# A change to a kernel

A Trainium2 kernel in Tile for eight cores. Each change is traced through the code before it is run; then its result is given, and at the end why.

## The inputs

From the reference program:

~~~python
D_MODEL = 1024
BATCH = 1
SEQ = 512
DEPTH = 2
CHUNK = 64
HEAD_DIM = 64
RET_HEADS = 6
SB_HEADS = 6
GLA_HEADS = 4
RET_W = RET_HEADS * HEAD_DIM
SB_W = SB_HEADS * HEAD_DIM
GLA_W = GLA_HEADS * HEAD_DIM
GLA_GATE_RANK = 16
GLA_TAU = 16.0
D_FF = 2816
FFN_CONV = 3
SB_BLOCK = 128
ROPE_BASE = 10000.0
EPS = 1e-6
IN_COLS = 4 * RET_W + 3 * SB_W + 4 * GLA_W + GLA_GATE_RANK
kernel_name = "hybrid_retention_stickbreak_gla_convffn"
_drawn_inputs = setup_float32
def setup_float32(seed: int = 0) -> dict:
    key = jax.random.key(0)
    ks = jax.random.split(key, 20)
    f32 = jnp.float32
    nrm = lambda k, shape, sc: jax.random.normal(k, shape, f32) * sc
    L, D = DEPTH, D_MODEL
    return {
        "x": nrm(ks[0], (BATCH, SEQ, D), 1.0),
        "c": nrm(ks[1], (BATCH, D), 1.0),
        "ada_w": nrm(ks[2], (L, D, 6 * D), 0.5 * D ** -0.5),
        "ada_b": nrm(ks[3], (L, 6 * D), 0.02),
        "pre_mix_g": 1.0 + nrm(ks[4], (L, D), 0.05),
        "post_mix_g": 1.0 + nrm(ks[5], (L, D), 0.05),
        "w_in": nrm(ks[6], (L, D, IN_COLS), D ** -0.5),
        "gla_w2": nrm(ks[7], (L, GLA_GATE_RANK, GLA_W), GLA_GATE_RANK ** -0.5),
        "gla_b": nrm(ks[8], (L, GLA_W), 0.1),
        "ret_norm_g": 1.0 + nrm(ks[9], (L, RET_W), 0.05),
        "gla_norm_g": 1.0 + nrm(ks[10], (L, GLA_W), 0.05),
        "w_out": nrm(ks[11], (L, D, D), D ** -0.5),
        "pre_ffn_g": 1.0 + nrm(ks[12], (L, D), 0.05),
        "post_ffn_g": 1.0 + nrm(ks[13], (L, D), 0.05),
        "w_up": nrm(ks[14], (L, D, 2 * D_FF), D ** -0.5),
        "conv_w": nrm(ks[15], (L, FFN_CONV, D_FF), FFN_CONV ** -0.5),
        "conv_b": nrm(ks[16], (L, D_FF), 0.02),
        "w_down": nrm(ks[17], (L, D_FF, D), D_FF ** -0.5),
    }
def setup_float32(seed=0):
    import zlib
    import numpy as np
    out = dict(_drawn_inputs(seed))
    spreads = {}
    factors = {'gla_b': 6.36,
     'ret_norm_g': 4.789,
     'gla_norm_g': 5.187,
     'post_ffn_g': 2.82,
     'conv_b': 7.504}
    for name, (base, spread) in spreads.items():
        noise = np.random.default_rng([zlib.crc32(name.encode()), seed]).standard_normal(out[name].shape)
        drawn = base * np.exp(spread * noise) if base else spread * noise
        out[name] = __import__('jax').numpy.asarray(drawn.astype(out[name].dtype))
    for name, factor in factors.items():
        out[name] = (out[name] * factor).astype(out[name].dtype)
    return out
def setup_inputs():
    return {k: jnp.asarray(v).astype(jnp.bfloat16) for k, v in setup_float32(0).items()}
~~~

## The kernel

This version passes the check below. Parts that the changes do not touch are left out, as marked.

~~~python
import numpy as np
import ml_dtypes
from contextlib import ExitStack
import concourse.bass as bass
from concourse import mybir
BF = mybir.dt.bfloat16
F32 = mybir.dt.float32
AF = mybir.ActivationFunctionType
OP = mybir.AluOpType
AX = mybir.AxisListType
G8 = [list(range(8))]
EPS = 1e-6
BIG = float(2.0 ** 60)
CORES = ("core_a", "core_b", "hbm")
NLE = "natural_log_exp_and_others"
def input_shard_spec():
    return {
        "conv_w": (None, None, CORES),
        "conv_b": (None, CORES),
    }
def _bf(a):
    return np.ascontiguousarray(a).astype(ml_dtypes.bfloat16)
def _tables():
    cos = np.ones((8, 128, 512), np.float32)
    sin = np.zeros((8, 128, 512), np.float32)
    fl = np.zeros((8, 128, 12), np.float32)
# ... lines 27 to 30 left out
    for r in range(8):
        if r < 6:
            cos[r, 0:32], cos[r, 32:64] = c, c
            sin[r, 0:32], sin[r, 32:64] = s, -s
            fl[r, 0:64, 1] = np.log1p(-(2.0 ** (-5.0 - r)))
            fl[r, :, 2] = -1.0 / 64
            fl[r, :, 3] = 1.0
            fl[r, 64:, 3] = 0.125
            fl[r, :, 7] = 1.0
# ... lines 40 to 45 left out
        else:
            fl[r, :, 0] = -1.0 / 16
            fl[r, :, 3] = 1.0
            fl[r, :, 4] = 1.0
            fl[r, :, 6] = 1.0
# ... lines 51 to 59 left out
    same = (i[:, None] // 64) == (i[None, :] // 64)
    mats = np.zeros((128, 5, 128), np.float32)
# ... lines 62 to 67 left out
    wide = np.zeros((128, 3, 512), np.float32)
    wide[:, 0, 0:256] = np.tile((i[:, None] % 64) <= j[None, :], (1, 4))
    wide[:, 0, 256:512] = np.tile((i[:, None] % 64) > j[None, :], (1, 4))
    wide[:, 1] = np.tile(np.where(i[:, None] >= i[None, :], -30000.0, 0.0), (1, 4))
# ... lines 72 to 77 left out
def kernel(tc, ins, outs):
    with tc.manual_schedule(engines={mybir.EngineType.Activation, mybir.EngineType.DVE, mybir.EngineType.PE,
                                     mybir.EngineType.SP}):
        _body(tc, ins, outs)
def _body(tc, ins, outs):
# ... lines 83 to 94 left out
    with ExitStack() as es:
        cp = es.enter_context(tc.sbuf_pool(name="const", bufs=1))
        wp = es.enter_context(tc.sbuf_pool(name="wts", bufs=1))
        sp = es.enter_context(tc.sbuf_pool(name="work", bufs=1))
        pp = es.enter_context(tc.psum_pool(name="ps", bufs=6))
        pw = es.enter_context(tc.psum_pool(name="psw", bufs=1))
        dp = es.enter_context(tc.tile_pool(name="dr", bufs=1, space=bass.MemoryType.DRAM))
        xf = wp.tile([128, 4, 1024], BF, name="xf", tag="wd0")
        xsq = wp.tile([128, 2, 1024], BF, name="xsq", tag="wd1")
        mats = cp.tile([128, 5, 128], BF, name="mats")
        for i in range(4):
            sy.dma_start(out=xf[:, i, :], in_=ins["x"][0, 128 * i:128 * i + 128, :])
            if i == 0:
                smalls = cp.tile([96, 128], BF, name="smalls")
# ... lines 109 to 115 left out
        Y = sy.snap(((pid + 2) // 8) * pid * 64)
# ... lines 117 to 122 left out
        def ps(name, dt=F32, shape=None):
            return pp.tile(shape or [128, 512], dt, name=name, tag="b")
        def wb(name, shape=None):
            return sp.tile(shape or [128, 512], BF, name=name, tag="b", bufs=18)
        def wf(name, shape=None):
            return sp.tile(shape or [128, 512], F32, name=name, tag="f", bufs=5)
        def sm(name, shape, bufs=2, dt=F32):
            return sp.tile(shape, dt, name=name, tag=name, bufs=bufs)
        def after(ins_, on):
            tc.add_manual_dep(ins_.ins, on.ins.name, mybir.DependencyInfo(mybir.DependencyClass.Sync, mybir.DependencyReason.DATA),
                              reason="keeps out of the way of the exchanges")
# ... lines 134 to 136 left out
        def ld(**kw):
            d = sy.dma_start(**kw)
            if len(hist) >= 4:
                after(d, hist[-4])
            hist.append(d)
            return d
        s.preload_act_table_set("silu_and_others")
        ADA = {}
        def load_ada(key, l, c0, n, tag):
            a = ADA[key] = wp.tile([128, 8, n], BF, name=f"ada{key}", tag=tag)
            step = 4 if n < 768 else 2
            return [ld(out=a[:, k:k + step, :], in_=ins["ada_w"][l, 128 * k:128 * (k + step), bass.ds(c0, n)].rearrange("(k p) n -> p k n", p=128))
                    for k in range(0, 8, step)][0]
# ... lines 150 to 154 left out
        fl = cp.tile([128, 12], F32, name="fl")
        sy.dma_start(out=fl[:], in_=d_fl[bass.ds(pid, 1)].rearrange("o p f -> p (o f)"))
        f32c = cp.tile([128, 256], F32, name="f32c")
        xin = sp.tile([128, 512], BF, name="xin", tag="b", bufs=18)
        W = [dict(wi=wp.tile([128, 8, 544], BF, name=f"wi{l}", tag=f"wi{l}")) for l in range(2)]
        def col(a, b):
            return P64 + a + isg * b + Y
        def load_in(l, part):
            wi = W[l]["wi"]
            src = ins["w_in"][l]
            first = None
            if part == 0:
                first = sy.dma_start(out=wi[:, :, 512:528], in_=src[:, 3712:3728].rearrange("(k p) n -> p k n", p=128))
            for j, d in (((2, 128), (3, 192), (0, 0), (1, 64)), ((6, 384), (7, 448)), ((4, 256), (5, 320)))[part]:
                dm = sy.dma_start(out=wi[:, :, d:d + 64], in_=src[:, bass.ds(col(*offs[j]), 64)].rearrange("(k p) n -> p k n", p=128))
                first = first or dm
            return first
        def load_out(l):
            wo = W[l]["wo"] = wp.tile([128, 8, 1024], BF, name=f"wo{l}", tag=f"wo{l}")
            src = ins["w_out"][l]
            first = None
            for q in range(2):
                d = ld(out=wo[0:64, 3 * q:3 * q + 3, :], in_=src[192 * q:192 * q + 192, :].rearrange("(r p) n -> p r n", p=64))
                first = first or d
                ld(out=wo[64:128, 3 * q:3 * q + 3, :], in_=src[384 + 192 * q:384 + 192 * q + 192, :].rearrange("(r p) n -> p r n", p=64))
            ld(out=wo[:, 6:8, :], in_=src[768:1024, :].rearrange("(r p) n -> p r n", p=128))
            return first
        def load_up(l):
            wu = W[l]["wu"] = wp.tile([128, 8, 704], BF, name=f"wu{l}", tag=f"wu{l}")
            src = ins["w_up"][l]
            first = None
            for k in range(0, 8, 4):
                for z in range(2):
                    d = ld(out=wu[:, k:k + 4, 352 * z:352 * z + 352],
                                 in_=src[k * 128:(k + 4) * 128, bass.ds(p352 + 2816 * z, 352)].rearrange("(k p) n -> p k n", p=128))
                    first = first or d
            return first
        def load_down(l, i, lo=0, hi=8):
            src = ins["w_down"][l].rearrange("(r q) n -> q r n", q=352)
            rows = 128 if i < 2 else 96
            if lo == 0:
                W[l]["wd", i] = wp.tile([128, 8, 1024], BF, name=f"wd{i}", tag=f"wd{i}")
            w = W[l]["wd", i]
            return [ld(out=w[0:rows, q:q + 1, :], in_=src[128 * i:128 * i + rows, q:q + 1, :]) for q in range(lo, hi)][0]
        for l in range(2):
            g.memset(W[l]["wi"][:, :, 528:544], 0.0)
        cosb = cp.tile([128, 512], BF, name="cosb")
        sinb = cp.tile([128, 512], BF, name="sinb")
        wide = cp.tile([128, 3, 512], BF, name="wide")
        cvt = cp.tile([128, 192], BF, name="cvt")
        gcols = cp.tile([128, 2, 4], BF, name="gcols")
        v.memset(gcols[:], 0.0)
        w2 = cp.tile([128, 2, 128], BF, name="w2")
        v.memset(w2[:], 0.0)
        convr = cp.tile([8, 352], BF, name="convr")
# ... lines 210 to 217 left out
        def small_loads(on):
            ds = []
            for l in range(2):
                ds.append(g.dma_start(out=gcols[0:64, l, 1:2], in_=ins["ret_norm_g"][l, bass.ds(greto, 64)].rearrange("(p o) -> p o", o=1)))
                ds.append(g.dma_start(out=gcols[:, l, 2:3], in_=ins["gla_norm_g"][l, bass.ds(gglao, 128)].rearrange("(p o) -> p o", o=1)))
            for l in range(2):
                ds.append(g.dma_start(out=convr[4 * l:4 * l + 3, :], in_=ins["conv_w"][l]))
                ds.append(g.dma_start(out=convr[4 * l + 3:4 * l + 4, :], in_=ins["conv_b"][l:l + 1, :]))
            for d in ds:
                after(d, on)
        def loads_s(on):
            after(sy.dma_start(out=wide[:], in_=d_wide[:]), on)
            load_in(0, 1)
            load_ada("0b", 0, p512 + 2048, 512, "wd2")
            sy.dma_start(out=cosb[:], in_=d_cos[bass.ds(pid, 1)].rearrange("o p f -> p (o f)"))
            sy.dma_start(out=sinb[:], in_=d_sin[bass.ds(pid, 1)].rearrange("o p f -> p (o f)"))
            sy.dma_start(out=cvt[:], in_=d_cv[bass.ds(pid, 1)].rearrange("o p f -> p (o f)"))
            load_in(0, 2)
            sy.dma_start(out=f32c[:], in_=d_f32c[:])
            for h in range(2):
                sy.dma_start(out=xin[64 * h:64 * h + 64, :], in_=ins["x"][0, bass.ds(P64, 64), 512 * h:512 * h + 512])
        ident, perm, triU, ones, blk = (mats[:, n, :] for n in range(5))
        pairm = f32c[:, 0:128]
        epsb = cp.tile([128, 1], F32, name="epsb")
        v.memset(epsb[:], EPS)
        one64 = cp.tile([128, 64], BF, name="one64")
        v.memset(one64[:], 1.0)
        vm = cp.tile([128, 4, 2, 2, 64], BF, name="vm")
        v.memset(vm[:], 0.0)
        qPz = [cp.tile([128, 512], BF, name=f"qP{z}") for z in range(2)]
        for z in range(2):
            v.memset(qPz[z][:], 0.0)
        acs = cp.tile([128, 8], F32, name="acs")
        v.memset(acs[:], 0.0)
        Brow = cp.tile([128, 3, 1024], BF, name="Brow")
        v.memset(Brow[:], 0.0)
        def mods_local(key, n, ab):
            pm = ps("pm")
            for k in range(8):
                for i in range(n):
                    t.matmul(pm[:, i:i + 1], lhsT=ADA[key][:, k, 128 * i:128 * i + 128], rhs=sc[:, k:k + 1],
                             start=(k == 0 and i == 0), stop=(k == 7), skip_group_check=True)
            ml = cp.tile([128, n], F32, name=f"ml{key}")
            anchor[0] = v.tensor_tensor(ml[:], pm[:, 0:n], ab, OP.add)
            return ml
        def mods_gather(key, l, part0, n, ml):
            mr = cp.tile([128, 8, n], F32, name=f"mr{key}")
            with tc.collective(replica_groups=G8, shared_outs=[mr[:]], sems=1) as cc:
                inc = cc.remote_dma_broadcast_einops(mr[:], ml[:], remote_sem=cc.sems[0], repeat="R p c -> S p R c")
                cc.wait_inc(cc.sems[0], inc, acquire=[mr[:]])
            flat = mr[:].rearrange("p a b -> p (a b)")
            return {(l, part0 + i): flat[:, 8 * i:8 * i + 8] for i in range(n)}
        def warm(n):
            w = pw.tile([128, 2, 512], F32, name="warm", tag="w")
            for _ in range(n):
                t.matmul(w[:, 0, :], lhsT=ident, rhs=mats[:, 0:4, :], start=True, stop=True, skip_group_check=True)
        sc = cp.tile([128, 8], BF, name="sc")
        ssx = sm("ssx", [128, 4], 1)
        rx = sm("rx0", [128, 4], 1)
        gT = cp.tile([128, 4, 2, 8], F32, name="gT")
        adab = cp.tile([128, 2, 6], F32, name="adab")
        def square(i):
            if i % 2 == 0:
                s.activation(xsq[:, 0, :], xf[:, i, :], AF.Square, accum_out=ssx[:, i:i + 1])
            else:
                v.scalar_tensor_tensor(xsq[:, 1, :], xf[:, i, :], 1.0, xf[:, i, :], OP.mult, OP.mult, accum_out=ssx[:, i:i + 1])
# ... lines 284 to 295 left out
        dgx = cp.tile([128, 4, 128], BF, name="dgx")
# ... lines 297 to 299 left out
        KT = [(i, 2 * b + h, 4 * h + 2 * i + b) for i in range(2) for b in range(2) for h in range(2)]
        rows_d = {}
        def rows_a(M, l):
            names = [("G", 0, 0), ("A", 0, 1), ("G", 0, 1), ("B", 0, 1)] if l == 0 else \
                    [("A", 1, 0), ("A", 1, 1), ("G", 1, 0), ("G", 1, 1), ("B", 1, 0), ("B", 1, 1)]
            stack = cp.tile([128, len(names), 8], F32, name=f"stk{l}")
            for q, (kind, _, j) in enumerate(names):
                if kind == "A":
                    v.scalar_tensor_tensor(stack[:, q, :], M[l, 3 * j + 1], 1.0, gT[:, 2 * j, l, :], OP.add, OP.mult)
                elif kind == "B":
                    v.tensor_copy(stack[:, q, :], M[l, 3 * j])
                else:
                    v.tensor_tensor(stack[:, q, :], M[l, 3 * j + 2], gT[:, 2 * j + 1, l, :], OP.mult)
            return stack, names, l
        def rows_b(e, stack, names, l):
            n = len(names) * 8
            nr = sum(key[0] != "B" for key in names)
            nb = len(names) - nr
            pr = ps("pr")
            t.transpose(pr[0:n, 0:128], stack[:].rearrange("p a b -> p (a b)"), f32c[:, 128:256])
            rb = cp.tile([n, 128], BF, name=f"rb{l}")
            v.tensor_copy(rb[:], pr[0:n, 0:128])
            db = dp.tile([n, 128], BF, name=f"db{l}")
            e.dma_start(out=db[:], in_=rb[:])
            tl = cp.tile([128, nr, 512], BF, name=f"rows{l}")
            for h in range(2):
                src = db[0:8 * nr, :].rearrange("(q e) p -> q e p", e=8)[:, 4 * h:4 * h + 4, :].rearrange("q e p -> q (e p)")
                e.dma_start(out=tl[64 * h:64 * h + 64], in_=src.unsqueeze(0).broadcast_to([64, nr, 512]))
            slot = 0 if l == 0 else 1
            e.dma_start(out=Brow[0:1, slot:slot + nb, :].rearrange("o a b -> o (a b)"),
                        in_=db[8 * nr:n, :].rearrange("a b -> (a b)").unsqueeze(0))
            for q, key in enumerate(names):
                rows_d[key] = tl[:, q, :] if q < nr else slot + q - nr
        def hn_tiles():
            return [sp.tile([128, 8, 4, 64], BF, name=f"hn{i}", tag=f"hn{i}", bufs=1) for i in range(2)]
        M = mods_gather("0a", 0, 0, 2, ml0)
        after(load_in(0, 0), anchor[0])
        A0 = cp.tile([128, 8], F32, name="A0")
        v.scalar_tensor_tensor(A0[:], M[0, 1], 1.0, gT[:, 0, 0, :], OP.add, OP.mult)
        B0 = cp.tile([128, 8], F32, name="B0")
# ... lines 340 to 342 left out
        hn = hn_tiles()
# ... lines 344 to 353 left out
        blkc = cp.tile([128, 128], BF, name="blkc")
        gnorm = cp.tile([128, 2], F32, name="gnorm")
        nglab = cp.tile([128, 2], F32, name="nglab")
        v.tensor_scalar(nglab[:], gcols[:, :, 0], -1.0, None, OP.mult)
        v.tensor_scalar(blkc[:], blk, fl[:, 11:12], None, OP.mult)
        x = sp.tile([128, 512], F32, name="xo", tag="xo", bufs=2)
        sx = sm("sx", [128, 1])
        cw = cp.tile([128, 3, 8], F32, name="cw")
        def gate_norms():
            for l in range(2):
                tmp = cp.tile([128, 1], F32, name=f"gtmp{l}")
                v.tensor_scalar(tmp[:], gcols[:, l, 2:3], fl[:, 6:7], None, OP.mult)
                v.scalar_tensor_tensor(gnorm[:, l:l + 1], gcols[:, l, 1:2], fl[:, 5:6], tmp[:], OP.mult, OP.add)
# ... lines 367 to 380 left out
        def post(py, x, sx, l, j, nxt):
# ... lines 382 to 384 left out
            if nxt is not None:
                A = rows_d[("A",) + nxt]
# ... lines 387 to 434 left out
            with tc.collective(replica_groups=G8, shared_outs=[h_[:] for h_ in hn], sems=2) as cc:
                for i in range(2):
# ... lines 437 to 444 left out
                    hl = sp.tile([128, 4, 64], BF, name=f"hl{i}", tag=f"hl{i}", bufs=2)
# ... lines 446 to 452 left out
            xo = sp.tile([128, 512], F32, name="xo", tag="xo", bufs=2)
            v.scalar_tensor_tensor(xo[:], u[:], r[:], x[:], OP.mult, OP.add)
            return xo, sx2, hn
        MM = dict(start=False, stop=False, skip_group_check=True)
        def mixer(hn, l, loads):
            wi = W[l]["wi"]
            pgl, pk, pq = ps("pgl"), ps("pk"), ps("pq")
            def glm(m):
                for j in range(4):
                    n = 4 * m + j
                    i, q, k = KT[n]
                    t.matmul(pgl[32 * j:32 * j + 32, :], lhsT=wi[:, k, 512:544], rhs=hn[i][:, :, q, :],
                             start=(m == 0), stop=(m == 1), tile_position=(0, 32 * j))
            def pm(p, c0, lo, hi):
                for n in range(lo, hi):
                    i, q, k = KT[n]
                    t.matmul(p[:], lhsT=wi[:, k, c0:c0 + 128], rhs=hn[i][:, :, q, :], start=(n == 0), stop=(n == 7))
            glm(0)
            pm(pk, 128, 0, 4)
            pm(pq, 0, 0, 4)
            glm(1)
            gl = wb("gl")
            glc = s.copy(gl[:], pgl[:])
            loads(0, gate[0] or glc)
            pm(pk, 128, 4, 8)
            pga = ps("pga")
            t.matmul(pga[:], lhsT=w2[:, l, :], rhs=gl[:], start=True, stop=True)
            pm(pq, 0, 4, 8)
            spg = wf("spg")
            s.activation(spg[:], pga[:], AF.Softplus, scale=-1.0, bias=nglab[:, l:l + 1])
            kb = wb("kb")
            s.copy(kb[:], pk[:])
            qb = wb("qb")
            s.activation(qb[:], pq[:], AF.Copy, scale=fl[:, 3:4])
            la = wf("la")
            v.tensor_scalar(la[:], spg[:], fl[:, 0:1], fl[:, 1:2], OP.mult, OP.add)
            bc = wf("bc", [128, 8, 64])
            v.tensor_tensor_scan(bc[:].rearrange("p a b -> p (a b)"), wide[:, 2, :], la[:], 0.0, OP.mult, OP.add)
            bm = wf("bm", [128, 8, 64])
            v.tensor_tensor(bm[:], bc[:], bc[:, :, 31:32].broadcast_to([128, 8, 64]), OP.subtract)
            v.tensor_scalar(bm[:], bm[:], 40.0, -40.0, OP.min, OP.max)
            ac = sm("ac", [128, 7], 1)
            g.tensor_tensor(ac[:], bc[:, 1:8, 31], bc[:, 0:7, 31], OP.subtract)
            g.tensor_tensor(ac[:], ac[:], bc[:, 0:7, 63], OP.add)
            pvf = ps("pvf")
            pm(pvf, 384, 0, 3)
            zD, zA, zB = ps("zD"), ps("zA"), ps("zB")
            Q, K = qb[64:128, :], kb[64:128, :]
            t.matmul(zD[:], lhsT=ident, rhs=wide[:, 1, :], start=True, stop=False, skip_group_check=True)
# ... lines 502 to 504 left out
            t.matmul(zA[:, 384:512], lhsT=K[:, 256:384], rhs=Q[:, 384:512], **MM)
            t.matmul(zB[:, 0:256], lhsT=K[:, 128:256], rhs=Q[:, 256:512], start=True, stop=False, skip_group_check=True)
            sD, sA, sB = wb("sD"), wb("sA"), wb("sB", [128, 256])
            s.activation(sD[:], zD[:], AF.Softplus)
            s.activation(sA[:], zA[:], AF.Softplus)
            s.activation(sB[:], zB[:, 0:256], AF.Softplus)
            def rot_c(src, name):
                c1, s1 = wb(name + "c"), wb(name + "s")
                v.tensor_tensor(c1[:], src[:], cosb[:], OP.mult)
                g.tensor_tensor(s1[:], src[:], sinb[:], OP.mult)
                return c1, s1
            def rot_p(cs, name):
                p = ps(name + "p")
                t.matmul(p[:], lhsT=ident, rhs=cs[0][:], start=True, stop=False)
                t.matmul(p[:], lhsT=perm, rhs=cs[1][:], start=False, stop=True)
                return p
            def rot(src, name):
                return rot_p(rot_c(src, name), name)
            s.preload_act_table_set(NLE)
            if l == 0:
                ml0b = mods_local("0b", 4, adab[:, 0, 2:6])
            pm(pvf, 384, 3, 8)
            if l == 0:
                M.update(mods_gather("0b", 0, 2, 4, ml0b))
            krp = rot(kb, "kr")
            qrc = rot_c(qb, "qr")
            vf = wb("vf")
            v.tensor_copy(vf[:], pvf[:])
            pv = pw.tile([128, 4, 256], F32, name="pv", tag="w")
            for tt in range(4):
                t.matmul(pv[:, tt, 0:192], lhsT=vf[:, 128 * tt:128 * tt + 128], rhs=cvt[:], start=True, stop=True, skip_group_check=True)
            qrp = rot_p(qrc, "qr")
            EP, EN = wb("EP"), wb("EN")
            bmf = bm[:].rearrange("p a b -> p (a b)")
            s.activation(EN[:], bmf, AF.Exp, scale=-1.0)
            s.activation(acs[:, 0:7], ac[:], AF.Exp)
            Ar = wb("Ar", [128, 64, 8])
            g.tensor_copy(Ar[:], acs[:].unsqueeze(1).broadcast_to([128, 64, 8]))
            s.activation(EP[:], bmf, AF.Exp)
            def mul(a, b, name):
                o = wb(name)
                v.tensor_tensor(o[:], a[:], b[:], OP.mult)
                return o
            t.matmul(zD[:], lhsT=triU, rhs=sD[:], **MM)
            t.matmul(zA[:], lhsT=triU, rhs=sA[:], **MM)
            t.matmul(zA[:, 0:384], lhsT=ones, rhs=sD[:, 128:512], **MM)
            t.matmul(zA[:, 128:384], lhsT=ones, rhs=sB[:], **MM)
            t.matmul(zA[:, 256:384], lhsT=ones, rhs=sA[:, 384:512], **MM)
            t.matmul(zA[:, 384:512], lhsT=ones, rhs=sD[:, 384:512], **MM)
            aD, aA, aB = wb("aD"), wb("aA"), wb("aB", [128, 256])
            s.activation(aD[:], zD[:], AF.Exp)
            qr = wb("qr")
            s.copy(qr[:], qrp[:])
            s.activation(aA[:], zA[:], AF.Exp)
            kN = mul(krp, EN, "kN")
            vb = wb("vb", [128, 4, 128])
            vsb = wb("vsb", [128, 4, 64])
            v.tensor_copy(vb[:], pv[:, :, 0:128])
            for h in range(2):
                g.tensor_copy(vm[64 * h:64 * h + 64, :, :, h, :], vb[64 * h:64 * h + 64, :, :].rearrange("p a (b c) -> p a b c", b=2))
            kP = mul(krp, EP, "kP")
            for z in range(2):
                pr = slice(64 * z, 64 * z + 64)
                v.tensor_tensor(qPz[z][pr, :], qr[pr, :], EP[pr, :], OP.mult)
            qN = mul(qr, EN, "qN")
            if l == 0:
                rows0 = rows_a(M, 0)
                gate_norms()
            ptk = ps("ptk", BF, [128, 1024])
            for tt in range(4):
                t.transpose(ptk[:, 128 * tt:128 * tt + 128], kN[:, 128 * tt:128 * tt + 128], ident)
            t.matmul(zB[:, 0:256], lhsT=triU, rhs=sB[:], **MM)
            t.matmul(zB[:, 0:256], lhsT=ones, rhs=sD[:, 256:512], **MM)
            t.matmul(zB[:, 128:256], lhsT=ones, rhs=sA[:, 384:512], **MM)
            knT = wb("knT", [128, 4, 128])
            s.copy(knT[:].rearrange("p a b -> p (a b)"), ptk[:, 0:512])
            s.activation(aB[:], zB[:, 0:256], AF.Exp)
            s.copy(vsb[:], pv[:, :, 128:192])
            pg = ps("pg")
            pm(pg, 256, 0, 4)
            pkv = ps("pkv", F32, [128, 64, 8])
            pkr = pkv[:].rearrange("p e c -> p c e")
            for tt in range(4):
                for z in range(2):
                    t.matmul(pkr[64 * z:64 * z + 64, 2 * tt:2 * tt + 2, :], lhsT=knT[:, tt, 64 * z:64 * z + 64],
                             rhs=vm[:, tt, z, :, :], start=True, stop=True, skip_group_check=True)
            pm(pg, 256, 4, 8)
            eg = wb("eg")
            s.activation(eg[:], pg[:], AF.Exp, scale=-1.0)
            Sx = wb("Sx", [128, 64, 8])
            v.tensor_tensor_scan(Sx[:].rearrange("p a b -> p (a b)"), pkv[:].rearrange("p a b -> p (a b)"),
                                 Ar[:].rearrange("p a b -> p (a b)"), 0.0, OP.add, OP.mult)
            if l == 0:
                rows_b(g, *rows0)
            aS = []
            for z in range(2):
                pr = slice(64 * z, 64 * z + 64)
                p = ps(f"pS{z}", F32, [128, 2, 4, 64])
                for m, (a, b) in enumerate(((kN, qPz[z]), (kP, qN))):
                    for c in range(8):
                        h = c % 2
                        cs = slice(64 * c, 64 * c + 64)
                        t.matmul(p[64 * h:64 * h + 64, m, c // 2, :], lhsT=a[pr, cs], rhs=b[pr, cs], start=True, stop=True, skip_group_check=True)
                o = wb(f"aS{z}", [128, 2, 4, 64])
                v.tensor_tensor(o[:].rearrange("p a b c -> p (a b c)"), p[:].rearrange("p a b c -> p (a b c)"), wide[:, 0, :], OP.mult)
                aS.append(o)
            gs = wb("gs")
            s.activation(gs[:], pg[:], AF.Identity, scale=gnorm[:, l:l + 1], bias=fl[:, 9:10])
            v.tensor_scalar(eg[:], eg[:], BIG, None, OP.min)
            lg = wb("lg")
            s.activation(lg[:], eg[:], AF.Ln, bias=1.0)
            sg = wb("sg")
            s.activation(sg[:], lg[:], AF.Exp, scale=fl[:, 8:9])
            gg = mul(gs, sg, "gg")
            po = pw.tile([128, 2, 512], F32, name="po", tag="w")
            ob = po[64:128]
            for h in range(2):
                for j in range(4):
                    t.matmul(ob[:, h, 64 * j:64 * j + 64], lhsT=vsb[:, j, :], rhs=aD[:, 128 * j + 64 * h:128 * j + 64 * h + 64],
                             start=(j == 0), stop=False, skip_group_check=True)
                aAh = aA[:].rearrange("p (b h t) -> p b h t", h=2, t=64)[:, :, h, :]
                aBh = aB[:].rearrange("p (b h t) -> p b h t", h=2, t=64)[:, :, h, :]
                t.matmul(ob[:, h, 64:256], lhsT=vsb[:, 0, :], rhs=aAh[:, 0:3, :], **MM)
                t.matmul(ob[:, h, 128:256], lhsT=vsb[:, 1, :], rhs=aBh, **MM)
                t.matmul(ob[:, h, 192:256], lhsT=vsb[:, 2, :], rhs=aAh[:, 3, :], **MM)
            for z in range(2):
                pr = slice(64 * z, 64 * z + 64)
                for m in range(2):
                    for c in range(8):
                        h, p4 = c % 2, c // 2
                        t.matmul(po[pr, h, 64 * p4:64 * p4 + 64], lhsT=vb[64 * h:64 * h + 64, p4, pr], rhs=aS[z][64 * h:64 * h + 64, m, p4, :],
                                 start=(z == 0 and m == 0 and c < 2), stop=False, skip_group_check=True)
            for c in (2, 4, 6, 1, 3, 5, 7):
                h, p4 = c % 2, c // 2
                for z in range(2):
                    t.matmul(po[64 * z:64 * z + 64, h, 64 * p4:64 * p4 + 64], lhsT=Sx[:].rearrange("p e c -> p c e")[:, c - 1, :],
                             rhs=qPz[z][:, 64 * c:64 * c + 64], start=False, stop=(c >= 6), skip_group_check=True)
            osq = wb("osq", [128, 2, 256])
            lv = wf("lv", [128, 2, 256])
            og = wb("og", [128, 2, 4, 64])
# ... lines 645 to 647 left out
            for h in range(2):
                s.activation(osq[:, h, :], po[:, h, 0:256], AF.Square)
                t.matmul(pvar[h][:, 0:256], lhsT=blkc[:], rhs=osq[:, h, :], start=True, stop=True)
                v.tensor_tensor(og[:, h], po[:, h, 0:256].rearrange("p (a t) -> p a t", t=64), gg[:].rearrange("p (a h t) -> p h a t", h=2, t=64)[:, h], OP.mult)
# ... lines 652 to 660 left out
            rxm = sp.tile([128, 8, 64], BF, name="rxm", tag="rxm")
# ... lines 662 to 677 left out
        def ffn(hn, l, loads):
            wu = W[l]["wu"]
            pvls = [None]
            hx = [sp.tile([128, 8, 64], BF, name=f"hx{i}", tag=f"hx{i}") for i in range(3)]
            def up(p, i, z, lo=0, hi=8):
                n = 128 if i < 2 else 96
                c0 = 352 * z + 128 * i
                for m in range(lo, hi):
                    a, q, k = KT[m]
                    t.matmul(p[0:n, :], lhsT=wu[:, k, c0:c0 + n], rhs=hn[a][:, :, q, :], start=(m == 0), stop=(m == 7))
                    if i == 0 and z == 0 and m == 4:
                        loads(0, gate[0])
# ... lines 690 to 709 left out
            def down(i):
                n = 128 if i < 2 else 96
                wd = W[l]["wd", i]
                for c in range(2):
                    for r in range(8):
                        for h in range(2):
                            m = t.matmul(py[c][64 * h:64 * h + 64, 0:256], lhsT=hx[i][0:n, r, :],
                                         rhs=wd[0:n, r, 512 * h + 256 * c:512 * h + 256 * c + 256],
                                         start=(i == 0 and r == 0), stop=(i == 2 and r == 7), tile_position=(0, 64 * h))
                            if c == 0 and r == 0 and h == 0 and i == 2:
                                anchor[0] = m
# ... lines 721 to 751 left out
        def loads_m(l):
            def f(n, on):
                if n == 0:
                    a = load_out(l)
                    if l == 0:
                        load_ada("1", 1, p768, 768, "wo1")
                    load_down(l, 0, 0, 3 if l == 0 else 8)
                else:
                    a = load_up(l)
                    if l == 0:
                        load_down(l, 0, 3, 7)
                after(a, on)
            return f
# ... lines 765 to 781 left out
        py = mixer(hn, 0, loads_m(0))
        x, sx, hn = post(py, x, sx, 0, 0, (0, 1))
        py = ffn(hn, 0, loads_f(0))
        x, sx, hn = post(py, x, sx, 0, 1, (1, 0))
        py = mixer(hn, 1, loads_m(1))
        x, sx, hn = post(py, x, sx, 1, 0, (1, 1))
        py = ffn(hn, 1, loads_f(1))
        xo = post(py, x, sx, 1, 1, None)
        xa = [sp.tile([128, 8, 256], BF, name=f"xa{i}", tag=f"hn{i}", bufs=1) for i in range(2)]
# ... lines 791 to 799 left out
~~~

## The check

Each version is built for the chip and then run in the instruction-level simulator with its race detector on. The run must end, and the outputs must be finite and agree with the reference within bounds. A version can fail by a data race, a semaphore race, a deadlock, NaN or inf, wrong values, a read of memory that it has not written, or a refusal by the build. The simulator fills memory that was never written with NaN and refuses most reads of bytes that still belong to an earlier tile. Tile gives a tile its slot at its first write; tiles of one tag take their slots in the order in which the code first writes them, while other ready work may be reordered; a deadlock over slots is found when the kernel is built.

## Change 1, to the kernel above

~~~diff
--- before.py
+++ after.py
@@ -32,8 +32,7 @@
         if r < 6:
             cos[r, 0:32], cos[r, 32:64] = c, c
             sin[r, 0:32], sin[r, 32:64] = s, -s
-            fl[r, 0:64, 1] = np.log1p(-(2.0 ** (-5.0 - r)))
-            fl[r, :, 2] = -1.0 / 64
+            fl[r, 0:64, 1] = np.log(np.expm1(-16.0 * np.log1p(-(2.0 ** (-5.0 - r)))))
             fl[r, :, 3] = 1.0
             fl[r, 64:, 3] = 0.125
             fl[r, :, 7] = 1.0
@@ -44,7 +43,7 @@
             fl[r, 64:, 10] = 1.0
             fl[r, 0:64, 11] = 1.0
         else:
-            fl[r, :, 0] = -1.0 / 16
+            fl[r, :, 0] = -1.0
             fl[r, :, 3] = 1.0
             fl[r, :, 4] = 1.0
             fl[r, :, 6] = 1.0
@@ -97,7 +96,7 @@
         wp = es.enter_context(tc.sbuf_pool(name="wts", bufs=1))
         sp = es.enter_context(tc.sbuf_pool(name="work", bufs=1))
         pp = es.enter_context(tc.psum_pool(name="ps", bufs=6))
-        pw = es.enter_context(tc.psum_pool(name="psw", bufs=1))
+        pw = es.enter_context(tc.psum_pool(name="psw", bufs=2))
         dp = es.enter_context(tc.tile_pool(name="dr", bufs=1, space=bass.MemoryType.DRAM))
         xf = wp.tile([128, 4, 1024], BF, name="xf", tag="wd0")
         xsq = wp.tile([128, 2, 1024], BF, name="xsq", tag="wd1")
@@ -242,11 +241,6 @@
         v.memset(epsb[:], EPS)
         one64 = cp.tile([128, 64], BF, name="one64")
         v.memset(one64[:], 1.0)
-        vm = cp.tile([128, 4, 2, 2, 64], BF, name="vm")
-        v.memset(vm[:], 0.0)
-        qPz = [cp.tile([128, 512], BF, name=f"qP{z}") for z in range(2)]
-        for z in range(2):
-            v.memset(qPz[z][:], 0.0)
         acs = cp.tile([128, 8], F32, name="acs")
         v.memset(acs[:], 0.0)
         Brow = cp.tile([128, 3, 1024], BF, name="Brow")
@@ -268,9 +262,9 @@
             flat = mr[:].rearrange("p a b -> p (a b)")
             return {(l, part0 + i): flat[:, 8 * i:8 * i + 8] for i in range(n)}
         def warm(n):
-            w = pw.tile([128, 2, 512], F32, name="warm", tag="w")
+            w = pw.tile([128, 512], F32, name="warm", tag="w")
             for _ in range(n):
-                t.matmul(w[:, 0, :], lhsT=ident, rhs=mats[:, 0:4, :], start=True, stop=True, skip_group_check=True)
+                t.matmul(w[:], lhsT=ident, rhs=mats[:, 0:4, :], start=True, stop=True, skip_group_check=True)
         sc = cp.tile([128, 8], BF, name="sc")
         ssx = sm("ssx", [128, 4], 1)
         rx = sm("rx0", [128, 4], 1)
@@ -354,7 +348,7 @@
         blkc = cp.tile([128, 128], BF, name="blkc")
         gnorm = cp.tile([128, 2], F32, name="gnorm")
         nglab = cp.tile([128, 2], F32, name="nglab")
-        v.tensor_scalar(nglab[:], gcols[:, :, 0], -1.0, None, OP.mult)
+        v.tensor_scalar(nglab[:], gcols[:, :, 0], fl[:, 0:1], fl[:, 1:2], OP.mult, OP.add)
         v.tensor_scalar(blkc[:], blk, fl[:, 11:12], None, OP.mult)
         x = sp.tile([128, 512], F32, name="xo", tag="xo", bufs=2)
         sx = sm("sx", [128, 1])
@@ -467,35 +461,36 @@
                 for n in range(lo, hi):
                     i, q, k = KT[n]
                     t.matmul(p[:], lhsT=wi[:, k, c0:c0 + 128], rhs=hn[i][:, :, q, :], start=(n == 0), stop=(n == 7))
-            glm(0)
             pm(pk, 128, 0, 4)
             pm(pq, 0, 0, 4)
+            pm(pk, 128, 4, 8)
+            glm(0)
             glm(1)
+            kb = wb("kb")
+            s.copy(kb[:], pk[:])
+            pm(pq, 0, 4, 8)
             gl = wb("gl")
-            glc = s.copy(gl[:], pgl[:])
+            glc = v.tensor_copy(gl[:], pgl[:])
             loads(0, gate[0] or glc)
-            pm(pk, 128, 4, 8)
+            def rot_parts(src, name):
+                c1, s1 = wb(name + "c"), wb(name + "s")
+                v.tensor_tensor(c1[:], src[:], cosb[:], OP.mult)
+                for a, b in ((0, 32), (32, 0)):
+                    g.tensor_tensor(s1[a:a + 32, :], src[b:b + 32, :], sinb[b:b + 32, :], OP.mult)
+                return c1, s1
+            def rot_add(cs):
+                v.tensor_tensor(cs[0][0:64, :], cs[0][0:64, :], cs[1][0:64, :], OP.add)
+                return cs[0]
+            krc = rot_parts(kb, "kr")
             pga = ps("pga")
             t.matmul(pga[:], lhsT=w2[:, l, :], rhs=gl[:], start=True, stop=True)
-            pm(pq, 0, 4, 8)
-            spg = wf("spg")
-            s.activation(spg[:], pga[:], AF.Softplus, scale=-1.0, bias=nglab[:, l:l + 1])
-            kb = wb("kb")
-            s.copy(kb[:], pk[:])
             qb = wb("qb")
             s.activation(qb[:], pq[:], AF.Copy, scale=fl[:, 3:4])
-            la = wf("la")
-            v.tensor_scalar(la[:], spg[:], fl[:, 0:1], fl[:, 1:2], OP.mult, OP.add)
-            bc = wf("bc", [128, 8, 64])
-            v.tensor_tensor_scan(bc[:].rearrange("p a b -> p (a b)"), wide[:, 2, :], la[:], 0.0, OP.mult, OP.add)
-            bm = wf("bm", [128, 8, 64])
-            v.tensor_tensor(bm[:], bc[:], bc[:, :, 31:32].broadcast_to([128, 8, 64]), OP.subtract)
-            v.tensor_scalar(bm[:], bm[:], 40.0, -40.0, OP.min, OP.max)
-            ac = sm("ac", [128, 7], 1)
-            g.tensor_tensor(ac[:], bc[:, 1:8, 31], bc[:, 0:7, 31], OP.subtract)
-            g.tensor_tensor(ac[:], ac[:], bc[:, 0:7, 63], OP.add)
+            spg = wf("spg")
+            s.activation(spg[:], pga[:], AF.Softplus, scale=fl[:, 0:1], bias=nglab[:, l:l + 1])
+            qrc = rot_parts(qb, "qr")
             pvf = ps("pvf")
-            pm(pvf, 384, 0, 3)
+            pm(pvf, 384, 0, 1)
             zD, zA, zB = ps("zD"), ps("zA"), ps("zB")
             Q, K = qb[64:128, :], kb[64:128, :]
             t.matmul(zD[:], lhsT=ident, rhs=wide[:, 1, :], start=True, stop=False, skip_group_check=True)
@@ -504,110 +499,100 @@
             t.matmul(zA[:, 0:384], lhsT=K[:, 0:128], rhs=Q[:, 128:512], start=True, stop=False, skip_group_check=True)
             t.matmul(zA[:, 384:512], lhsT=K[:, 256:384], rhs=Q[:, 384:512], **MM)
             t.matmul(zB[:, 0:256], lhsT=K[:, 128:256], rhs=Q[:, 256:512], start=True, stop=False, skip_group_check=True)
+            bc = wf("bc", [128, 8, 64])
+            v.tensor_tensor_scan(bc[:].rearrange("p a b -> p (a b)"), wide[:, 2, :], spg[:], 0.0, OP.mult, OP.add)
             sD, sA, sB = wb("sD"), wb("sA"), wb("sB", [128, 256])
             s.activation(sD[:], zD[:], AF.Softplus)
             s.activation(sA[:], zA[:], AF.Softplus)
             s.activation(sB[:], zB[:, 0:256], AF.Softplus)
-            def rot_c(src, name):
-                c1, s1 = wb(name + "c"), wb(name + "s")
-                v.tensor_tensor(c1[:], src[:], cosb[:], OP.mult)
-                g.tensor_tensor(s1[:], src[:], sinb[:], OP.mult)
-                return c1, s1
-            def rot_p(cs, name):
-                p = ps(name + "p")
-                t.matmul(p[:], lhsT=ident, rhs=cs[0][:], start=True, stop=False)
-                t.matmul(p[:], lhsT=perm, rhs=cs[1][:], start=False, stop=True)
-                return p
-            def rot(src, name):
-                return rot_p(rot_c(src, name), name)
             s.preload_act_table_set(NLE)
+            bm = wf("bm", [128, 8, 64])
+            v.tensor_tensor(bm[:], bc[:], bc[:, :, 31:32].broadcast_to([128, 8, 64]), OP.subtract)
+            v.tensor_scalar(bm[:], bm[:], 640.0, -640.0, OP.min, OP.max)
+            ac = sm("ac", [128, 7], 1)
+            v.tensor_tensor(ac[:], bc[:, 1:8, 31], bc[:, 0:7, 31], OP.subtract)
+            v.tensor_tensor(ac[:], ac[:], bc[:, 0:7, 63], OP.add)
             if l == 0:
                 ml0b = mods_local("0b", 4, adab[:, 0, 2:6])
-            pm(pvf, 384, 3, 8)
+            pm(pvf, 384, 1, 8)
             if l == 0:
                 M.update(mods_gather("0b", 0, 2, 4, ml0b))
-            krp = rot(kb, "kr")
-            qrc = rot_c(qb, "qr")
+            kr = rot_add(krc)
             vf = wb("vf")
             v.tensor_copy(vf[:], pvf[:])
-            pv = pw.tile([128, 4, 256], F32, name="pv", tag="w")
-            for tt in range(4):
-                t.matmul(pv[:, tt, 0:192], lhsT=vf[:, 128 * tt:128 * tt + 128], rhs=cvt[:], start=True, stop=True, skip_group_check=True)
-            qrp = rot_p(qrc, "qr")
-            EP, EN = wb("EP"), wb("EN")
-            bmf = bm[:].rearrange("p a b -> p (a b)")
-            s.activation(EN[:], bmf, AF.Exp, scale=-1.0)
-            s.activation(acs[:, 0:7], ac[:], AF.Exp)
-            Ar = wb("Ar", [128, 64, 8])
-            g.tensor_copy(Ar[:], acs[:].unsqueeze(1).broadcast_to([128, 64, 8]))
-            s.activation(EP[:], bmf, AF.Exp)
-            def mul(a, b, name):
-                o = wb(name)
-                v.tensor_tensor(o[:], a[:], b[:], OP.mult)
-                return o
+            qr = rot_add(qrc)
             t.matmul(zD[:], lhsT=triU, rhs=sD[:], **MM)
             t.matmul(zA[:], lhsT=triU, rhs=sA[:], **MM)
             t.matmul(zA[:, 0:384], lhsT=ones, rhs=sD[:, 128:512], **MM)
             t.matmul(zA[:, 128:384], lhsT=ones, rhs=sB[:], **MM)
             t.matmul(zA[:, 256:384], lhsT=ones, rhs=sA[:, 384:512], **MM)
             t.matmul(zA[:, 384:512], lhsT=ones, rhs=sD[:, 384:512], **MM)
-            aD, aA, aB = wb("aD"), wb("aA"), wb("aB", [128, 256])
-            s.activation(aD[:], zD[:], AF.Exp)
-            qr = wb("qr")
-            s.copy(qr[:], qrp[:])
-            s.activation(aA[:], zA[:], AF.Exp)
-            kN = mul(krp, EN, "kN")
-            vb = wb("vb", [128, 4, 128])
-            vsb = wb("vsb", [128, 4, 64])
-            v.tensor_copy(vb[:], pv[:, :, 0:128])
-            for h in range(2):
-                g.tensor_copy(vm[64 * h:64 * h + 64, :, :, h, :], vb[64 * h:64 * h + 64, :, :].rearrange("p a (b c) -> p a b c", b=2))
-            kP = mul(krp, EP, "kP")
-            for z in range(2):
-                pr = slice(64 * z, 64 * z + 64)
-                v.tensor_tensor(qPz[z][pr, :], qr[pr, :], EP[pr, :], OP.mult)
-            qN = mul(qr, EN, "qN")
-            if l == 0:
-                rows0 = rows_a(M, 0)
-                gate_norms()
-            ptk = ps("ptk", BF, [128, 1024])
+            pv = pw.tile([128, 4, 128], F32, name="pv", tag="w")
             for tt in range(4):
-                t.transpose(ptk[:, 128 * tt:128 * tt + 128], kN[:, 128 * tt:128 * tt + 128], ident)
+                t.matmul(pv[:, tt, :], lhsT=vf[:, 128 * tt:128 * tt + 128], rhs=cvt[:, 0:128], start=True, stop=True, skip_group_check=True)
+                t.matmul(zB[:, 256 + 64 * tt:320 + 64 * tt], lhsT=vf[:, 128 * tt:128 * tt + 128], rhs=cvt[:, 128:192], **MM)
             t.matmul(zB[:, 0:256], lhsT=triU, rhs=sB[:], **MM)
             t.matmul(zB[:, 0:256], lhsT=ones, rhs=sD[:, 256:512], **MM)
             t.matmul(zB[:, 128:256], lhsT=ones, rhs=sA[:, 384:512], **MM)
+            EP, EN = wb("EP"), wb("EN")
+            bmf = bm[:].rearrange("p a b -> p (a b)")
+            s.activation(EN[:], bmf, AF.Exp, scale=1.0 / 16)
+            s.activation(acs[:, 0:7], ac[:], AF.Exp, scale=-1.0 / 16)
+            s.activation(EP[:], bmf, AF.Exp, scale=-1.0 / 16)
+            Ar = wb("Ar", [128, 64, 8])
+            g.tensor_copy(Ar[:], acs[:].unsqueeze(1).broadcast_to([128, 64, 8]))
+            def mul(a, b, name):
+                o = wb(name)
+                v.tensor_tensor(o[:], a[:], b[:], OP.mult)
+                return o
+            kN = mul(kr, EN, "kN")
+            ptk = pw.tile([128, 1024], BF, name="ptk", tag="w")
+            for tt in range(4):
+                t.transpose(ptk[:, 128 * tt:128 * tt + 128], kN[:, 128 * tt:128 * tt + 128], ident)
+            vb = wb("vb", [128, 4, 128])
+            v.tensor_copy(vb[:], pv[:])
+            aD, aA, aB = wb("aD"), wb("aA"), wb("aB", [128, 256])
+            s.activation(aD[:], zD[:], AF.Exp)
             knT = wb("knT", [128, 4, 128])
             s.copy(knT[:].rearrange("p a b -> p (a b)"), ptk[:, 0:512])
+            kP = mul(kr, EP, "kP")
+            qP = mul(qr, EP, "qP")
+            qN = mul(qr, EN, "qN")
+            s.activation(aA[:], zA[:], AF.Exp)
             s.activation(aB[:], zB[:, 0:256], AF.Exp)
-            s.copy(vsb[:], pv[:, :, 128:192])
+            vsb = wb("vsb", [128, 4, 64])
+            s.copy(vsb[:].rearrange("p a b -> p (a b)"), zB[:, 256:512])
             pg = ps("pg")
             pm(pg, 256, 0, 4)
             pkv = ps("pkv", F32, [128, 64, 8])
             pkr = pkv[:].rearrange("p e c -> p c e")
             for tt in range(4):
-                for z in range(2):
-                    t.matmul(pkr[64 * z:64 * z + 64, 2 * tt:2 * tt + 2, :], lhsT=knT[:, tt, 64 * z:64 * z + 64],
-                             rhs=vm[:, tt, z, :, :], start=True, stop=True, skip_group_check=True)
-            pm(pg, 256, 4, 8)
-            eg = wb("eg")
-            s.activation(eg[:], pg[:], AF.Exp, scale=-1.0)
+                for h in range(2):
+                    for z in range(2):
+                        t.matmul(pkr[64 * z:64 * z + 64, 2 * tt + h, :], lhsT=knT[64 * h:64 * h + 64, tt, 64 * z:64 * z + 64],
+                                 rhs=vb[64 * h:64 * h + 64, tt, 64 * z:64 * z + 64], start=True, stop=True, skip_group_check=True)
             Sx = wb("Sx", [128, 64, 8])
             v.tensor_tensor_scan(Sx[:].rearrange("p a b -> p (a b)"), pkv[:].rearrange("p a b -> p (a b)"),
                                  Ar[:].rearrange("p a b -> p (a b)"), 0.0, OP.add, OP.mult)
-            if l == 0:
-                rows_b(g, *rows0)
+            pS = [ps(f"pS{z}", F32, [128, 2, 4, 64]) for z in range(2)]
+            for m, (a, b) in enumerate(((kN, qP), (kP, qN))):
+                for c in range(8):
+                    h = c % 2
+                    cs = slice(64 * c, 64 * c + 64)
+                    for z in range(2):
+                        pr = slice(64 * z, 64 * z + 64)
+                        t.matmul(pS[z][64 * h:64 * h + 64, m, c // 2, :], lhsT=a[pr, cs], rhs=b[pr, cs], start=True, stop=True, skip_group_check=True)
+            pm(pg, 256, 4, 8)
             aS = []
             for z in range(2):
-                pr = slice(64 * z, 64 * z + 64)
-                p = ps(f"pS{z}", F32, [128, 2, 4, 64])
-                for m, (a, b) in enumerate(((kN, qPz[z]), (kP, qN))):
-                    for c in range(8):
-                        h = c % 2
-                        cs = slice(64 * c, 64 * c + 64)
-                        t.matmul(p[64 * h:64 * h + 64, m, c // 2, :], lhsT=a[pr, cs], rhs=b[pr, cs], start=True, stop=True, skip_group_check=True)
                 o = wb(f"aS{z}", [128, 2, 4, 64])
-                v.tensor_tensor(o[:].rearrange("p a b c -> p (a b c)"), p[:].rearrange("p a b c -> p (a b c)"), wide[:, 0, :], OP.mult)
+                v.tensor_tensor(o[:].rearrange("p a b c -> p (a b c)"), pS[z][:].rearrange("p a b c -> p (a b c)"), wide[:, 0, :], OP.mult)
                 aS.append(o)
+            if l == 0:
+                rows0 = rows_a(M, 0)
+                gate_norms()
+            eg = wb("eg")
+            s.activation(eg[:], pg[:], AF.Exp, scale=-1.0)
             gs = wb("gs")
             s.activation(gs[:], pg[:], AF.Identity, scale=gnorm[:, l:l + 1], bias=fl[:, 9:10])
             v.tensor_scalar(eg[:], eg[:], BIG, None, OP.min)
@@ -616,29 +601,33 @@
             sg = wb("sg")
             s.activation(sg[:], lg[:], AF.Exp, scale=fl[:, 8:9])
             gg = mul(gs, sg, "gg")
-            po = pw.tile([128, 2, 512], F32, name="po", tag="w")
-            ob = po[64:128]
+            po = [pw.tile([128, 512], F32, name=f"po{h}", tag="w") for h in range(2)]
             for h in range(2):
+                ob = po[h][64:128]
                 for j in range(4):
-                    t.matmul(ob[:, h, 64 * j:64 * j + 64], lhsT=vsb[:, j, :], rhs=aD[:, 128 * j + 64 * h:128 * j + 64 * h + 64],
+                    t.matmul(ob[:, 64 * j:64 * j + 64], lhsT=vsb[:, j, :], rhs=aD[:, 128 * j + 64 * h:128 * j + 64 * h + 64],
                              start=(j == 0), stop=False, skip_group_check=True)
                 aAh = aA[:].rearrange("p (b h t) -> p b h t", h=2, t=64)[:, :, h, :]
                 aBh = aB[:].rearrange("p (b h t) -> p b h t", h=2, t=64)[:, :, h, :]
-                t.matmul(ob[:, h, 64:256], lhsT=vsb[:, 0, :], rhs=aAh[:, 0:3, :], **MM)
-                t.matmul(ob[:, h, 128:256], lhsT=vsb[:, 1, :], rhs=aBh, **MM)
-                t.matmul(ob[:, h, 192:256], lhsT=vsb[:, 2, :], rhs=aAh[:, 3, :], **MM)
+                t.matmul(ob[:, 64:256], lhsT=vsb[:, 0, :], rhs=aAh[:, 0:3, :], **MM)
+                t.matmul(ob[:, 128:256], lhsT=vsb[:, 1, :], rhs=aBh, **MM)
+                t.matmul(ob[:, 192:256], lhsT=vsb[:, 2, :], rhs=aAh[:, 3, :], **MM)
+            Sr = Sx[:].rearrange("p e c -> p c e")
+            for n, c in enumerate((2, 1, 4, 3, 6, 5, 7)):
+                h, p4 = c % 2, c // 2
+                for z in range(2):
+                    pr = slice(64 * z, 64 * z + 64)
+                    t.matmul(po[h][pr, 64 * p4:64 * p4 + 64], lhsT=Sr[pr, c - 1, :], rhs=qP[pr, 64 * c:64 * c + 64],
+                             start=(z == 0 and n < 2), stop=False, skip_group_check=True)
             for z in range(2):
                 pr = slice(64 * z, 64 * z + 64)
                 for m in range(2):
                     for c in range(8):
                         h, p4 = c % 2, c // 2
-                        t.matmul(po[pr, h, 64 * p4:64 * p4 + 64], lhsT=vb[64 * h:64 * h + 64, p4, pr], rhs=aS[z][64 * h:64 * h + 64, m, p4, :],
-                                 start=(z == 0 and m == 0 and c < 2), stop=False, skip_group_check=True)
-            for c in (2, 4, 6, 1, 3, 5, 7):
-                h, p4 = c % 2, c // 2
-                for z in range(2):
-                    t.matmul(po[64 * z:64 * z + 64, h, 64 * p4:64 * p4 + 64], lhsT=Sx[:].rearrange("p e c -> p c e")[:, c - 1, :],
-                             rhs=qPz[z][:, 64 * c:64 * c + 64], start=False, stop=(c >= 6), skip_group_check=True)
+                        t.matmul(po[h][pr, 64 * p4:64 * p4 + 64], lhsT=vb[64 * h:64 * h + 64, p4, pr], rhs=aS[z][64 * h:64 * h + 64, m, p4, :],
+                                 start=False, stop=(m == 1 and c >= 6), skip_group_check=True)
+            if l == 0:
+                rows_b(g, *rows0)
             osq = wb("osq", [128, 2, 256])
             lv = wf("lv", [128, 2, 256])
             og = wb("og", [128, 2, 4, 64])
@@ -646,9 +635,10 @@
             mx = wb("mx")
             pvar = [ps(f"pvar{h}") for h in range(2)]
             for h in range(2):
-                s.activation(osq[:, h, :], po[:, h, 0:256], AF.Square)
+                s.activation(osq[:, h, :], po[h][:, 0:256], AF.Square)
                 t.matmul(pvar[h][:, 0:256], lhsT=blkc[:], rhs=osq[:, h, :], start=True, stop=True)
-                v.tensor_tensor(og[:, h], po[:, h, 0:256].rearrange("p (a t) -> p a t", t=64), gg[:].rearrange("p (a h t) -> p h a t", h=2, t=64)[:, h], OP.mult)
+            for h in range(2):
+                v.tensor_tensor(og[:, h], po[h][:, 0:256].rearrange("p (a t) -> p a t", t=64), gg[:].rearrange("p (a h t) -> p h a t", h=2, t=64)[:, h], OP.mult)
             for h in range(2):
                 s.activation(lv[:, h, :], pvar[h][:, 0:256], AF.Ln, bias=fl[:, 10:11])
                 s.activation(rs[:, h].rearrange("p a t -> p (a t)"), lv[:, h, :], AF.Exp, scale=-0.5)
~~~

### Trace

1. The hunks, in order.
 - `_tables`: retention `fl[r, 0:64, 1]` becomes log(expm1(-16·log1p(..))), `fl[r, :, 2]` goes, GLA `fl[r, :, 0]` becomes -1.
 - `pw`: `bufs` 1 to 2, tiles shrink from two banks to one.
 - `vm` and `qPz` with their memsets are removed.
 - `warm`: one-bank tile.
 - `nglab`: becomes gcols·fl0 + fl1.
 - Mixer front: projections reordered, `gl` copied on Vector, rotation by `rot_parts`/`rot_add`, `la` gone.
 - Mixer middle: scan on `spg`, clamp ±640, exps scaled by ±1/16, `pv` one bank, stick-breaking values in `zB[:, 256:512]`, `ptk` in tag "w".
 - State: `pkv` from half-height operands; both `pS` tiles written interleaved.
 - Output: `po` becomes two tiles, state products now contract 64 rows and come before the `aS` products; `rows_b` moved later.
 - Tail: Square and `og` loops split.

2. Gate arithmetic. For retention, fl0 is not set in the printed lines and the array starts at zero, so Softplus receives only the bias. Softplus(log(expm1(a))) = a = -16·log1p(-2^(-5-r)). `EP` with scale -1/16 gives exp of cumulated log1p, as before. For GLA, scale -1 and bias -gcols give softplus(-(x+b)), and -1/16 moves to the exps. Clamp 640/16 = 40 equals the old clamp. `acs` also takes -1/16, and its column 7 stays zero from the memset. On retention rows 64:128 the bias is 0, so spg = 0.693 per step where `la` was 0; within half a chunk this gives about 32·0.693/16 = 1.4 in the exponent, which is finite. Whether columns 64:128 of `cvt` cancel those rows is in the omitted table lines. The use of column 2 of `fl` in omitted lines is equally unseen; no printed line reads it.

3. Rotation. Formerly `perm` exchanged the halves of src·sin. Now a=0, b=32 gives `s1[0:32] = src[32:64]*sinb[32:64]`, with sin there -s; a=32, b=0 gives src[0:32]·s. The values agree. Rows 64:128 of `s1` are not written, and `rot_add` reads only 0:64. Rows 64:128 of `cs[0]` come from the full `c1` product. The two inputs of each GpSimd product share one start partition; the output starts in another quadrant. The Trainium skill does not say that GpSimd forbids such a shift. All operands are SBUF. The in-place add names identical elements.

4. PSUM slots. Tag "w" has two banks and tag "b" six, eight in all. Tag "b" first writes: `pk`, `pq`, `pgl`, `pga`, `pvf`, `zD` fill six. With `zD`, `zA`, `zB`, `pg` and `pkv` live, `pS0` takes the sixth bank, and `pS1` needs one of those five freed, such as `zD` by `aD`. Each freeing line stands earlier in the code. Tag "w": `pv`, `ptk`, then `po0` needs the `vb` copy and `po1` the `knT` copy, both earlier. No cycle appears in these lines.

5. SBUF tag "b", 18 slots. From `kb` to `knT` there are exactly 18 first writes. The nineteenth, `kP`, finds `kb`, `gl`, the two `s1` tiles, `qb` and `vf` already dead from earlier lines. No tile among them is waited on by a later reader. Tag "f" uses fewer tiles than before.

6. Shared `zB`. Does the new use lose data? The `start=True` product into `zB[:, 0:256]` clears the bits of the whole bank, so the first write to columns 256:512 with `**MM` overwrites. No later `start` hits `zB` before `vsb` reads it. The four column ranges 256+64·tt end at 512.

7. `po` bits. `ob` with j=0 clears quadrants 2 and 3 of each bank. State n=0 (c=2, h=0) and n=1 (c=1, h=1) with z=0 clear quadrants 0 and 1. State z=1 lands on bits set by `ob` and adds. In `po[0]`, columns 0:64 at z=0 are first written by c=0, m=0 of `aS`, bit clear, so it overwrites, and m=1 adds. The sums are complete.

8. `pkv`. Before, `lhsT=knT[:, tt, ...]` contracted 128 rows. Now it is `lhsT=knT[64 * h:64 * h + 64, tt, ...]` into `pkr[64 * z:64 * z + 64, 2 * tt + h, :]`. At tt=0: (h0,z0) is tile (0,0), quadrants 0-1, chunk 0; (h0,z1) is tile (0,64), quadrants 2-3; (h1,z0) is tile (64,0), quadrants 0-1, chunk 1; (h1,z1) is tile (64,64), quadrants 2-3. The middle trip tt=2 writes chunks 4 and 5 the same way, and tt=3 ends at chunk 7. All 16 products go to one 2 KiB bank.
 Are the first and third ordered? They use disjoint array rows, and the Trainium skill's page "TensorE: Matmul & The Clock Gate" says matmuls on different row groups run concurrently, starting about 4 ns apart. Their outputs are the same bank and quadrants, 64 fp32 columns each. The skill's page "PSUM — Partial Sum Buffer" says different row tiles must not access one bank together, and that the collision is an error from four columns up. Tile gives two TensorE instructions queue order only, which does not suffice across row tiles. No other line separates h=0 from h=1. This suspicion stays open as a fault.

9. Whether other places share it. `pS[z]` is written only by row tile z, one bank per row tile. The `aS` products use row tile h into `po[h]`. The new state products break that: in `po[1]`, c=7 z=0 uses tile (0,0) on quadrants 0-1; three matmuls later `aS` c=1 z=0 uses tile (64,0) on the same quadrants. The intervening c=0 product reuses tile (0,0), so overlap is narrower here, but no wait exists.

10. Remaining places. `pkv` scan order and reset are unchanged. `rows_b` still precedes `post`, which reads `rows_d`. `og` and Square read `po[h]` after all its writes, and Tile orders the bank between engines.

11. Weighing. Values, slots and bits close on printed lines. The unresolved fault is two row tiles writing `pkv`'s bank and quadrants with nothing between, met in the first mixer, with the `po` variant after it. The forecast is a PSUM bank conflict, tempered by the doubt whether the detector treats same-engine matmuls as concurrent.

Verdict before the run: it fails with a data race (chance of passing: 46 in 100).

### Result

The version failed with a data race.

~~~text
concourse.bass_interp.WorkerRaceCondition: Worker process crashed during simulation: 1 (exit code 1), 2 (exit code 1), 3 (exit code 1), 4 (exit code 1), 5 (exit code 1), 6 (exit code 1), 7 (exit code 1), 8 (exit code 1)
Worker 1 raised bass_rust.PsumBankConflict: PSUM bank conflict (core 0): PE WRITE(pkv_507) and the earlier PE WRITE(pkv_507) both use PSUM bank 3, partitions 0-31, and nothing orders them: the earlier instruction is PE instruction #296 and engine PE is only synchronized with PE instructions through #286. PSUM collision: two Tensor Engine matmuls from different row tiles (stationary operands at SBUF partitions 0 and 64, tiling mode 64x64) write the same PSUM bank quadrant (partitions 0-63 and 0-63) without ordering. The PE array runs different row tiles of one tiling mode concurrently; on trn2  [cut]
Prior Instruction I-508 :  PE Matmult wait:S[DVE_88]>=38 out=[dt.float32@pkv_507_set:[[512, 64], [8, 64]]] in=[dt.bfloat16@vb_484_set:[[512, 64], [1, 64]], dt.bfloat16@knT_490_set:[[512, 64], [1, 64]]] start_tensor_calc=True stop_tensor_calc=True tile_size=(64, 64) tile_position=(0, 0) ldweights=False  layer=timed_kernel
Current Instruction I-510 :  PE Matmult out=[dt.float32@pkv_507_set+1:[[512, 64], [8, 64]]] in=[dt.bfloat16@vb_484_set+32768:[[512, 64], [1, 64]], dt.bfloat16@knT_490_set+32768:[[512, 64], [1, 64]]] start_tensor_calc=True stop_tensor_calc=True tile_size=(64, 64) tile_position=(64, 0) ldweights=False  layer=timed_kernel
Prior Instruction Traceback:
File "kernel.py", line 80, in kernel
_body(tc, ins, outs)
File "kernel.py", line 772, in _body
py = mixer(hn, 0, loads_m(0))
File "kernel.py", line 572, in mixer
t.matmul(pkr[64 * z:64 * z + 64, 2 * tt + h, :], lhsT=knT[64 * h:64 * h + 64, tt, 64 * z:64 * z + 64],
Current Instru
~~~

## Trying a fix

Steps 8 and 9 found it: prior I-508 is `pkv` at tt=0, h=0, z=0, position (0, 0); current I-510 is h=1, z=0, position (64, 0). Both write quadrants 0-1. Zero-padded 128-row operands remove row tiles there and from the `po` state products.

~~~diff
--- before.py
+++ after.py
@@ -242,4 +242,9 @@
         one64 = cp.tile([128, 64], BF, name="one64")
         v.memset(one64[:], 1.0)
+        vm = cp.tile([128, 4, 2, 2, 64], BF, name="vm")
+        v.memset(vm[:], 0.0)
+        qPz = [cp.tile([128, 512], BF, name=f"qP{z}") for z in range(2)]
+        for z in range(2):
+            v.memset(qPz[z][:], 0.0)
         acs = cp.tile([128, 8], F32, name="acs")
         v.memset(acs[:], 0.0)
@@ -552,4 +557,6 @@
             vb = wb("vb", [128, 4, 128])
             v.tensor_copy(vb[:], pv[:])
+            for h in range(2):
+                g.tensor_copy(vm[64 * h:64 * h + 64, :, :, h, :], vb[64 * h:64 * h + 64, :, :].rearrange("p a (b c) -> p a b c", b=2))
             aD, aA, aB = wb("aD"), wb("aA"), wb("aB", [128, 256])
             s.activation(aD[:], zD[:], AF.Exp)
@@ -557,5 +564,7 @@
             s.copy(knT[:].rearrange("p a b -> p (a b)"), ptk[:, 0:512])
             kP = mul(kr, EP, "kP")
-            qP = mul(qr, EP, "qP")
+            for z in range(2):
+                pr = slice(64 * z, 64 * z + 64)
+                v.tensor_tensor(qPz[z][pr, :], qr[pr, :], EP[pr, :], OP.mult)
             qN = mul(qr, EN, "qN")
             s.activation(aA[:], zA[:], AF.Exp)
@@ -568,13 +577,12 @@
             pkr = pkv[:].rearrange("p e c -> p c e")
             for tt in range(4):
-                for h in range(2):
-                    for z in range(2):
-                        t.matmul(pkr[64 * z:64 * z + 64, 2 * tt + h, :], lhsT=knT[64 * h:64 * h + 64, tt, 64 * z:64 * z + 64],
-                                 rhs=vb[64 * h:64 * h + 64, tt, 64 * z:64 * z + 64], start=True, stop=True, skip_group_check=True)
+                for z in range(2):
+                    t.matmul(pkr[64 * z:64 * z + 64, 2 * tt:2 * tt + 2, :], lhsT=knT[:, tt, 64 * z:64 * z + 64],
+                             rhs=vm[:, tt, z, :, :], start=True, stop=True, skip_group_check=True)
             Sx = wb("Sx", [128, 64, 8])
             v.tensor_tensor_scan(Sx[:].rearrange("p a b -> p (a b)"), pkv[:].rearrange("p a b -> p (a b)"),
                                  Ar[:].rearrange("p a b -> p (a b)"), 0.0, OP.add, OP.mult)
             pS = [ps(f"pS{z}", F32, [128, 2, 4, 64]) for z in range(2)]
-            for m, (a, b) in enumerate(((kN, qP), (kP, qN))):
+            for m, (a, b) in enumerate(((kN, qPz), (kP, (qN, qN)))):
                 for c in range(8):
                     h = c % 2
@@ -582,5 +590,5 @@
                     for z in range(2):
                         pr = slice(64 * z, 64 * z + 64)
-                        t.matmul(pS[z][64 * h:64 * h + 64, m, c // 2, :], lhsT=a[pr, cs], rhs=b[pr, cs], start=True, stop=True, skip_group_check=True)
+                        t.matmul(pS[z][64 * h:64 * h + 64, m, c // 2, :], lhsT=a[pr, cs], rhs=b[z][pr, cs], start=True, stop=True, skip_group_check=True)
             pm(pg, 256, 4, 8)
             aS = []
@@ -618,5 +626,5 @@
                 for z in range(2):
                     pr = slice(64 * z, 64 * z + 64)
-                    t.matmul(po[h][pr, 64 * p4:64 * p4 + 64], lhsT=Sr[pr, c - 1, :], rhs=qP[pr, 64 * c:64 * c + 64],
+                    t.matmul(po[h][pr, 64 * p4:64 * p4 + 64], lhsT=Sr[:, c - 1, :], rhs=qPz[z][:, 64 * c:64 * c + 64],
                              start=(z == 0 and n < 2), stop=False, skip_group_check=True)
             for z in range(2):
~~~

The 8 `pkv` products and 14 state products span all 128 rows, so in `po[h]` the only 64-row products left are those of `aS`, on row tile h. The zeros keep chunks and heads apart. `vm` and `qPz` take 4 KiB per partition, which the kernel before the change already held; PSUM stays at eight banks. The main doubt is a later fault that the early stop hid, such as rounding in the new rotation or gate. Chance of passing: 77 in 100.

The patched version passed the check.

The pass confirms that the padded 128-row `pkv` and state products leave no row-tile conflict in the check; the patched version was not run on a chip. It cures the fault without a wait between the matmuls, though the `pkv` products now also depend on the GpSimd copies into `vm`. Given up are the half-height `pkv` and `po` state products and the removal of `vm` and `qPz`; the rest of the change stays. The `po` part was not run alone, so its need is not proven, and the printed code shows no further place to mend.

## Why change 1 failed

The rule comes from the Trainium skill's page "PSUM — Partial Sum Buffer": different row tiles of one tiling mode must not write one bank and quadrant unordered, even at disjoint columns. Before the change, the zeros in `vm` and `qPz` let these products contract all 128 rows.

A chip would be harmed: that page measured this collision on trn2 as error 1004 from four fp32 columns up, and each product writes 64.

The trace in hindsight. Step 8 decided it, and its order of products and its tiles hold. Step 9's second place was never reached by the failing run, which stopped in `pkv`. It recounts rightly for `po[1]`, and `po[0]` has the mirror case, which step 9 does not name: state products at z=1 use row tile 64 on quadrants 2-3, where the `aS` products with z=1, h=0 use row tile 0. The patched version mends both. Step 3's reading of `perm` and step 2's remark on `cvt` rest on left-out lines.

To carry over. When a change makes a matmul contract only part of the array's rows, or reorders such matmuls, list the start partition of each stationary operand beside the bank and quadrants of its output, and look for two row tiles of one tiling mode meeting in one bank quadrant without a wait or an explicit drain, even on disjoint columns.
